# A change to a kernel

A Trainium2 kernel in raw Bass. Each change is traced through the code before it is run; then its result is given, and at the end why.

## The inputs

From the reference program:

~~~python
D_MODEL = 1024
BATCH = 1
SEQ = 256
DEPTH = 2
DEC_BATCH = 8
DEC_SEQ = 1
PAST_LEN = 2048
PAGE_SIZE = 128
N_EVEN = (DEPTH + 1) // 2
N_ODD = DEPTH // 2
MIX_WIDTH = D_MODEL
HG_HEADS = 4
HG_DK = 128
HG_DV = MIX_WIDTH // 2 // HG_HEADS
GLA_HEADS = 4
GLA_DV = MIX_WIDTH // 2 // GLA_HEADS
GLA_DK = GLA_DV // 2
GLA_RANK = 16
GLA_GATE_NORM = 16.0
ML_HEADS = 4
ML_DV = MIX_WIDTH // ML_HEADS
ML_DK = ML_DV // 2
CONV_W = 4
ML_QK = 2 * ML_HEADS * ML_DK
D_FF_DENSE = 2816
D_FF_EXPERT = 3584
N_EXPERTS = 8
TOP_K = 2
CHUNK = 64
EPS = 1e-5
ALPHA = (2.0 * DEPTH) ** 0.25
BETA = (8.0 * DEPTH) ** -0.25
EVEN_WIDTHS = (HG_HEADS * HG_DK, HG_HEADS * HG_DK, HG_HEADS * HG_DV, HG_HEADS * HG_DV,
               GLA_HEADS * GLA_DK, GLA_HEADS * GLA_DK, GLA_HEADS * GLA_DV, GLA_HEADS * GLA_DV,
               GLA_RANK)
EVEN_IN = (2 * HG_HEADS * HG_DK + 2 * HG_HEADS * HG_DV + 2 * GLA_HEADS * GLA_DK
           + 2 * GLA_HEADS * GLA_DV + GLA_RANK)
F32 = jnp.float32
~~~

The reference program's inputs, by name, type and shape:

~~~text
x_prompt: float32 [1, 256, 1024]
x_sample: float32 [8, 1, 1024]
state_hgrn: float32 [1, 8, 4, 128, 128]
state_gla: float32 [1, 8, 4, 64, 128]
state_mlstm_C: float32 [1, 8, 4, 128, 256]
state_mlstm_n: float32 [1, 8, 4, 128]
state_mlstm_m: float32 [1, 8, 4]
state_mlstm_conv: float32 [1, 8, 3, 1024]
w_in_even: float32 [1, 1024, 3600]
hg_lower_bounds: float32 [2, 512]
w_gk: float32 [1, 16, 256]
b_gk: float32 [1, 256]
gn_hg: float32 [1, 128]
gn_gla: float32 [1, 128]
w_out_even: float32 [1, 1024, 1024]
w1_dense: float32 [1, 1024, 2816]
w3_dense: float32 [1, 1024, 2816]
w2_dense: float32 [1, 2816, 1024]
w_in_odd: float32 [1, 1024, 3080]
b_gate_odd: float32 [1, 8]
conv_w: float32 [1, 4, 1024]
conv_b: float32 [1, 1024]
hn_w: float32 [1, 1024]
w_out_odd: float32 [1, 1024, 1024]
w_router: float32 [1, 1024, 8]
w1_moe: float32 [1, 8, 1024, 3584]
w3_moe: float32 [1, 8, 1024, 3584]
w2_moe: float32 [1, 8, 3584, 1024]
ln1_g: float32 [2, 1024]
ln1_b: float32 [2, 1024]
ln2_g: float32 [2, 1024]
ln2_b: float32 [2, 1024]
~~~

## The kernel

This version passes the check below. Parts that the changes do not touch are left out, as marked.

~~~python
import concourse.bass as bass
from concourse import mybir
from contextlib import ExitStack
import numpy as np
F32 = mybir.dt.float32
F32R = mybir.dt.float32r
I32 = mybir.dt.int32
U32 = mybir.dt.uint32
ALU = mybir.AluOpType
ACT = mybir.ActivationFunctionType
AX = mybir.AxisListType
P = 128
D = 1024
KD = D // P
NP_ = 256
NS = 8
N = NP_ + NS
# ... lines 18 to 23 left out
GPAIR = GL // 2
# ... lines 25 to 28 left out
RANK = 16
FD = 2816 // P
MH = 4
# ... lines 32 to 34 left out
NE = 8
# ... lines 36 to 39 left out
RING = 4
# ... lines 41 to 43 left out
NSPLIT = 4
# ... lines 45 to 64 left out
SLOT = 3072
IN0 = [*range(0, 4), *range(20, 24), *range(4, 8), 16, 17, *range(24, 28), 18, 19, *range(12, 16), *range(8, 12)]
# ... lines 67 to 84 left out
NVEC = _at
# ... lines 86 to 90 left out
NCON = _at
def bc(ap, shape):
    return ap.to_broadcast(list(shape))
def decoder_step(nc, A):
    ctx = ExitStack()
    with ctx:
        filled = [SBUF_LOW]
        def sb(name, shape, dt=F32):
            filled[0] += -(-int(np.prod(shape[1:])) * 4 // 32) * 32
            assert filled[0] <= ARENA_AT, (name, filled[0], ARENA_AT)
            return ctx.enter_context(nc.sbuf_tensor(name, shape, dt))
# ... lines 102 to 104 left out
        def sem(name):
            return ctx.enter_context(nc.semaphore(name))
        ring = sb("ring", [P, RING, SLOT])
        con = sb("con", [P, NCON])
        whi, wlo = sb("whi", [P, NSPLIT, D], F32R), sb("wlo", [P, NSPLIT, D], F32R)
        high, low = sb("high", [P, KD * N], F32R), sb("low", [P, KD * N], F32R)
        Xh, Xl = (t[:, :].rearrange("p (k n) -> p k n", k=KD) for t in (high, low))
        xgh, xgl = (t[:, 0:KD * CAP].rearrange("p (k n) -> p k n", k=KD) for t in (high, low))
        hTh, hTl = (t[:, KD * CAP:KD * CAP + 2 * BLK].rearrange("p (b f n) -> p b f n", b=2, f=4) for t in (high, low))
        vec = sb("vec", [P, NVEC])
        wgr = sb("wgr", [P, KD, RANK])
        wgate = sb("wgate", [P, KD, 2 * MH])
        wrout = sb("wrout", [P, KD, NE])
        wgk = sb("wgk", [RANK, GPAIR * P])
        bgate = sb("bgate", [MH, 2])
        m0 = sb("m0", [MH, NS])
        X = sb("X", [P, KD, N])
# ... lines 122 to 128 left out
        bank = [ctx.enter_context(nc.psum_tensor(f"bank{b}", [P, 512], F32))[:, :] for b in range(8)]
# ... lines 130 to 155 left out
        S = region(KT * P).rearrange("p (j n) -> p j n", j=KT)
# ... lines 157 to 170 left out
        vrow = gate0[0:NS].rearrange("p j n -> p (j n)")[:, 0:D]
        vb = arena[:, VB_AT:VB_AT + NS * KT * P].rearrange("p (b j n) -> p b j n", b=NS, j=KT)
        vrows = nc.dram_tensor("vrows", (NS, D), F32).ap()
        first_h = in_arena("first_h", [P, 2 * HAHEAD * N], F32R, VB_AT)[:, :].rearrange("p (i f n) -> p i f n", i=2, f=HAHEAD)
        def hidden_parts(f):
            return (first_h[:, 0, f, :], first_h[:, 1, f, :]) if f < HAHEAD else (Xh[:, f % KD, :], Xl[:, f % KD, :])
# ... lines 177 to 182 left out
        Xin = [(Xh, Xl), (Yh, Yl)] + [(Xh, Xl)] * 3
# ... lines 184 to 194 left out
        vrow1 = ucsg[0:NS, 0:D]
# ... lines 196 to 199 left out
        vtokf = region(2 * D)
# ... lines 201 to 206 left out
        vb1 = [qkf[:, 0:D], qkf[:, D:2 * D], vtokf[:, 0:D], vtokf[:, D:2 * D], arena[:, DK_AT:DK_AT + D],
               arena[:, DK_AT + D:DK_AT + 2 * D], ogf[:, 0:D], ogf[:, D:2 * D]]
# ... lines 209 to 232 left out
        xtok = region(3 * D).rearrange("p (t n) -> p t n", t=3)
        sE = region(BLK)
        hb = region(BLK)
        xrow = region(D)
# ... lines 237 to 255 left out
        yh = in_arena("yh", [P, D], F32R, -(-cur[0] // 8) * 8)
        yl = in_arena("yl", [P, D], F32R, -(-cur[0] // 8) * 8 + D)
        GT = in_arena("GT", [P, N], F32R, -(-cur[0] // 8) * 8 + 2 * D)
# ... lines 259 to 261 left out
        xrows = nc.dram_tensor("xrows", (N + 1, D), F32).ap()
        idx = sb("idx", [P, 3, 8], U32)
        nmore = sb("nmore", [1, 1], I32)
# ... lines 265 to 275 stand in the diff
        gla_u_ready, gla_l_ready = sem("gla_u_ready"), sem("gla_l_ready")
# ... lines 277 to 283 stand in the diff
                                                                  sem("rstd_ready"), sem("scaled"), sem("x_ready"))
        part_ready, shift_ready, based, shifted = sem("part_ready"), sem("shift_ready"), sem("based"), sem("shifted")
        sqsum_ready, meansq_ready, var_ready, dsum_ready = (sem("sqsum_ready"), sem("meansq_ready"), sem("var_ready"),
# ... lines 287 to 290 left out
                                                              sem("qk_ready"), sem("og_ready"))
        lgi_ready, lga_ready, lgl_ready, rows_ready, exprow_ready = (sem("lgi_ready"), sem("lga_ready"), sem("lgl_ready"),
                                                                     sem("rows_ready"), sem("exprow_ready"))
# ... lines 294 to 300 stand in the diff
        xtok_ready, route1, route2, sel_ready, more_ready = (sem("xtok_ready"), sem("route1"), sem("route2"),
                                                             sem("sel_ready"), sem("more_ready"))
        racc_ready = sem("racc_ready")
# ... lines 304 to 317 left out
        for s in range(0, 28, 2):
            assert IN0[s + 1] == IN0[s] + 1
            loads.append(("w_in0", IN0[s], 2))
# ... lines 321 to 329 left out
        LS = {(n, i): s for s, (n, i, _) in enumerate(loads)}
        NL = len(loads)
# ... lines 332 to 339 left out
        for s in range(28):
            jobs += [("z", IN0[s])] + behind.get(s, [])
# ... lines 342 to 360 left out
        tiles = [(LS[("w_in0", IN0[s - s % 2])], s % 2, ("z", IN0[s])) for s in range(28)]
        tiles += [(LS[("w_out0", i - i % 3)], i % 3, ("mix", 0, i)) for i in range(KD)]
        T13 = len(tiles)
        tiles += [(LS[("w13", f)], i, (n, f)) for f in range(FD) for i, n in enumerate(("h1", "h3"))]
        T2 = len(tiles)
        tiles += [(LS[("w2", f - f % 3)], f % 3, ("w2", f)) for f in range(FD)]
        TIN1 = len(tiles)
        tiles += [(LS[("w_in1", l[0])], m, ("y", i)) for l in IN1_LOADS for m, i in enumerate(l)]
        TOUT1 = len(tiles)
        tiles += [(LS[("w_out1", i - i % 3)], i % 3, ("mix", 2, i)) for i in range(KD)]
        TOUT0, NT = 28, len(tiles)
        last_tile = {load: n for n, (load, _, _) in enumerate(tiles)}
# ... lines 373 to 375 left out
        def shift_bank(n):
            return bank[J[("mix", n, 1)] % 8]
# ... lines 378 to 380 left out
        def wait_slot_used(eng, load):
            eng.wait_ge(low_ready, last_tile[load] + 1)
        def wait_tile_used(eng, g):
            name = tiles[g][2]
# ... lines 385 to 395 left out
        def see(eng, name):
            eng.wait_ge(psum_ready, J[name] + 1)
            return bank[J[name] % 8]
# ... lines 399 to 415 left out
                self.n += 1
            def wait(self):
                self.eng.wait_ge(self.s, self.n)
# ... lines 419 to 426 stand in the diff
                    wait_slot_used(sp, s - RING)
                width = A[name].shape[2]
# ... lines 429 to 435 stand in the diff
                    if first and f < RING:
                        wait_slot_used(sp, NL + f - RING)
                    else:
                        sp.wait_ge(wlo_ready, job * GPJ + 3 * (f - RING + 1))
                    sp.dma_start(ring[:, (NL + f) % RING, :],
                                 A["w_moe"][bass.ds(row0 + f, 1)].rearrange("t p f -> p (t f)"))\
                      .then_inc(slot_loaded[(NL + f) % RING], 16)
            expert(0, 0, first=True)
            with sp.Fori(1, NE) as e:
                expert(e, e * FE)
            sp.wait_ge(more_ready, 1)
            more = sp.value_load(nmore[0:1, 0:1], min_val=0, max_val=MAXPASS - 1)
            with sp.If(more > 0):
                with sp.Fori(1, more + 1) as p:
                    with sp.Fori(0, NE) as e:
                        expert(p * NE + e, e * FE)
        @block.tensor
        def _(pe):
            at = [0]
            def job(name):
                assert jobs[at[0]] == name, (jobs[at[0]], name)
                n = at[0]
                at[0] += 1
                if n >= 8:
                    pe.wait_ge(bank_free[n % 8], n // 8)
                return bank[n % 8]
            def done(ins):
                ins.then_inc(psum_ready, 1)
# ... lines 464 to 471 left out
            def projection(first, last, stage):
                for g in range(first, last):
                    out = job(tiles[g][2])[:, 0:N]
                    pe.wait_ge(low_ready, g + 1)
                    for n, c in enumerate(OUT0_ORDER if stage == 1 else range(KD)):
                        if g == first:
                            pe.wait_ge(xl_ready, KD * stage + n + 1)
                        w = slice(c * P, (c + 1) * P)
                        hi, lo = Xin[stage]
                        mm = split_product(out, whi[:, g % NSPLIT, w], wlo[:, g % NSPLIT, w], hi[:, c, :], lo[:, c, :],
                                           n == 0, n == KD - 1)
                    done(mm)
            def spin(out, times, stationary, moving):
                for _ in range(times):
                    pe.matmul(out, stationary, moving, start=True, stop=True)
            def spin_on_tile(out, times, g):
                spin(out, times, whi[:, g % NSPLIT, 0:P], whi[:, g % NSPLIT, P:P + N])
            def projection_by_inputs(first, last, stage):
                outs = [job(tiles[g][2])[:, 0:N] for g in range(first, last)]
                pe.wait_ge(low_ready, last)
                n = stage - 2
                spin_on_tile(outs[0], 6, first)
                pe.wait_ge(var_ready, n + 1)
                spin_on_tile(outs[0], 5, first)
                pe.wait_ge(rstd_ready, n + 1)
                spin_on_tile(outs[0], 5, first)
                hi, lo = Xin[stage]
                for c in range(KD):
                    w = slice(c * P, (c + 1) * P)
                    pe.wait_ge(xh_ready, KD * stage + c + 1)
                    for g, out in zip(range(first, last), outs):
                        pe.matmul(out, whi[:, g % NSPLIT, w], hi[:, c, :], start=(c == 0), stop=False)
                        pe.matmul(out, wlo[:, g % NSPLIT, w], hi[:, c, :], start=False, stop=False)
                    pe.wait_ge(xl_ready, KD * stage + c + 1)
                    for g, out in zip(range(first, last), outs):
# ... lines 507 to 519 stand in the diff
                out = job(("kt", m))
                for i in range(4):
                    j, a = 2 * m + i // 2, i % 2
                    mm = pe.transpose(out[:, i * P:(i + 1) * P], k0[:, j, a * P:(a + 1) * P], ident)
# ... lines 524 to 538 left out
            def scores(part, pair):
                out = job((part, pair))
                j0, j1 = (0, HG) if part == "sch" else (HG, KT)
                first = heads_of(j0)[0]
                for c in (2 * pair, 2 * pair + 1):
                    lo = CH * (c % 2)
                    t = slice(c * CH, (c + 1) * CH)
                    for j in range(j0, j1):
                        h0, h1_ = heads_of(j)
                        mm = pe.matmul(out[lo:lo + CH, (h0 - first) * CH:(h1_ - first) * CH], k0[:, j, t], q0[:, h0:h1_, t],
# ... lines 549 to 566 left out
            def outputs(part, c):
                lo, a = CH * (c % 2), c // 2
                j0, j1 = (0, HG) if part == "oh" else (HG, KT)
                first = heads_of(j0)[0]
                out = job((part, c))
                for j in range(j0, j1):
                    h0, h1_ = heads_of(j)
                    if c:
                        pe.matmul(out[:, (h0 - first) * CH:(h1_ - first) * CH], Sp[c - 1][:, j, :],
                                  q0[:, h0:h1_, c * CH:(c + 1) * CH], start=True, stop=False)
                    for h in range(h0, h1_):
                        mm = pe.matmul(out[:, (h - first) * CH:(h - first + 1) * CH], vtok0[lo:lo + CH, h, a, :],
# ... lines 579 to 645 left out
            pe.wait_ge(sph_ready, 1)
# ... lines 647 to 651 left out
            pe.wait_ge(sph_ready, 2)
# ... lines 653 to 678 left out
            pe.wait_ge(spg_ready, 1)
# ... lines 680 to 683 left out
            pe.wait_ge(spg_ready, 2)
            outputs("og", 3)
            for h in range(HG):
                square_sum(h)
            projection(24, 25, 0)
            for h in range(HG, HV):
# ... lines 690 to 696 stand in the diff
                    mm = pe.matmul(shift_bank(n)[:, 0:N], part[:], R[:, k, :], start=(k == 0), stop=(k == 1))
                mm.then_inc(shift_ready, 1)
            def centred_sum(n, k):
                pe.wait_ge(r_ready, KD * n + k + 1)
                return pe.matmul(bank[J[("mean", n)] % 8][:, 0:N], ones, R[:, k, :], start=(n == 1 and k == 2),
                                 stop=(k == KD - 1))
            def square_sum_of(n, k, start=False, stop=False):
                pe.wait_ge(sq_ready, squares_at(n, k))
                return pe.matmul(bank[J[("var", n)] % 8][:, 0:N], ones, SQ[:, k, :], start=start, stop=stop)
# ... lines 706 to 711 left out
            def out_projection(first, stage, n):
                if n == 2:
                    pe.wait_ge(low_ready, first + 1)
# ... lines 715 to 724 stand in the diff
                g = first + KD - 1
                out = job(tiles[g][2])[:, 0:N]
                open_sums(n)
                open_square_sums(n)
                pe.wait_ge(low_ready, g + 1)
                hi, lo = Xin[stage]
                for i, c in enumerate(OUT0_ORDER if stage == 1 else range(KD)):
                    w = slice(c * P, (c + 1) * P)
                    mm = split_product(out, whi[:, g % NSPLIT, w], wlo[:, g % NSPLIT, w], hi[:, c, :], lo[:, c, :],
                                       i == 0, i == KD - 1)
                    if i == 5:
                        pe.wait_ge(dsum_ready, n // 2 + 1)
                        pe.matmul(bank[J[("mean", n)] % 8][:, 0:N], ones, SQ[:, 7, :], start=True, stop=False)
                done(mm)
                pe.wait_ge(sqsum_ready, n + 1)
                pe.matmul(bank[J[("var", n)] % 8][:, 0:N], ones, SQ[:, 0, :], start=True, stop=False)
                done(centred_sum(n, 7))
                done(square_sum_of(n, 7, stop=True))
            def layernorm():
                for k in range(KD):
                    pe.wait_ge(r_ready, KD * 3 + k + 1)
                    mm = pe.matmul(bank[0][:, 0:N], ones, R[:, k, :], start=(k == 0), stop=(k == KD - 1))
                mm.then_inc(psum_ready, 1)
                for k in range(KD):
                    pe.wait_ge(sq_ready, KD * 3 + k + 1)
                    mm = pe.matmul(bank[1][:, 0:N], ones, SQ[:, k, :], start=(k == 0), stop=(k == KD - 1))
# ... lines 751 to 755 left out
            for f in range(FD - 2):
                g = T2 + f
                pe.wait_ge(low_ready, g + 1)
                pe.wait_ge(hl_ready, f + 1)
                for j in range(KD):
                    if f == 0:
                        outs.append(job(("mix", 1, j))[:, 0:N])
                    w = slice(j * P, (j + 1) * P)
                    mm = split_product(outs[j], whi[:, g % NSPLIT, w], wlo[:, g % NSPLIT, w], *hidden_parts(f),
                                       f == 0, False)
                mm.then_inc(w2_used, 1)
            pe.wait_ge(low_ready, T2 + FD)
            pe.wait_ge(hl_ready, FD)
            for j in range(KD):
                w = slice(j * P, (j + 1) * P)
                for f in range(FD - 2, FD):
                    g = T2 + f
                    mm = split_product(outs[j], whi[:, g % NSPLIT, w], wlo[:, g % NSPLIT, w], *hidden_parts(f),
# ... lines 774 to 789 left out
            for k in range(2):
                mm = pe.matmul(bank[J[("var", 1)] % 8][:, 0:N], ones, SQ[:, k, :], start=False, stop=(k == 1))
            done(mm)
            def gate_logits():
                pe.wait_ge(x_ready, 2 * KD)
                out = job("gg")
                for c in range(KD):
                    for i in range(2):
                        mm = pe.matmul(out[32 * i:32 * i + MH, 0:N], wgate[:, c, i * MH:(i + 1) * MH], X[:, c, :],
# ... lines 799 to 876 left out
            def sample_sum():
                pe.wait_ge(qn_ready, 1)
# ... lines 879 to 987 left out
            def pick(j, b=SLOT_BANK):
                pe.wait_ge(g_ready, j + 1)
                for t, (_, n) in enumerate(TT):
                    mm = pe.matmul(bank[b][:, 0:2], G[0:n, t, :], picked[0:n, t, :], start=(t == 0), stop=(t == 2))
                mm.then_inc(slot_psum, 1)
            def gather_first():
                pe.wait_ge(g_ready, 1)
                pe.wait_ge(xtok_ready, 6)
                for k in range(KD):
                    for t, (_, n) in enumerate(TT):
                        mm = pe.matmul(bank[GATHER_BANK[k // 4]][:, (k % 4) * P:(k % 4 + 1) * P], xtok[0:n, t, k * P:(k + 1) * P],
# ... lines 999 to 1001 left out
            def gather(j):
                pe.wait_ge(row_loaded, j * 16)
                for k in range(KD):
                    mm = pe.transpose(bank[GATHER_BANK[k // 4]][:, (k % 4) * P:(k % 4 + 1) * P], xrow[:, k * P:(k + 1) * P], ident)
                    if k % 4 == 3:
                        mm.then_inc(xg_psum, 1)
            def granule(j, g):
                pe.wait_ge(wlo_ready, j * GPJ + (g + 1))
                return whi[:, g % NSPLIT, :], wlo[:, g % NSPLIT, :]
            def hidden(j, b, first=0, last=KD // 2):
# ... lines 1012 to 1014 left out
                for kp in range(first, last):
                    for i in range(2):
                        g = g0_ + 2 * kp + i
                        wh, wl = granule(j, g)
                        for kk in range(2):
                            k = 2 * kp + kk
                            c = slice(kk * BLK, (kk + 1) * BLK)
                            mm = split_product(bank[2 * (b % 2) + i], xgh[:, k, :], xgl[:, k, :], wh[:, c], wl[:, c],
# ... lines 1023 to 1026 left out
            def turn(j, b):
                pe.wait_ge(hb_ready, j * NBLK + (b + 1))
                for i in range(4):
                    mm = pe.transpose(bank[TURN_BANK][:, i * P:(i + 1) * P], hb[:, i * P:(i + 1) * P], ident)
                mm.then_inc(t_psum, 1)
            def down(j, b, first=0, end=8):
                if first == 0:
# ... lines 1034 to 1037 left out
                for step in range(first, end):
                    f, a = step // 2, step % 2
                    wh, wl = granule(j, W2_AT[b] + f)
                    c = slice(a * BLK, (a + 1) * BLK)
                    mm = split_product(bank[4 + a], hTh[:, b % 2, f, :], hTl[:, b % 2, f, :], wh[:, c], wl[:, c],
# ... lines 1043 to 1047 left out
            def scatter(j, last):
                for k in range(KD):
# ... lines 1050 to 1057 left out
                    out, y = bank[SCATTER_BANK[k]][:, 0:N], slice(k * P, (k + 1) * P)
# ... lines 1059 to 1083 left out
            spin(bank[spare_bank][:, 0:N], 10, Xh[:, 0, 0:P], Xh[:, 1, :])
            for b in range(8):
                wait_bank(b)
            spin(bank[spare_bank][:, 0:N], 6, Xh[:, 0, 0:P], Xh[:, 1, :])
# ... lines 1088 to 1095 left out
                expert(j)
            expert(more * NE + (NE - 1), last=True)
            layernorm()
        @block.scalar
# ... lines 1100 to 1127 stand in the diff
                return A_(out, see(act, name)[0:rows, 0:n], func, **kw)
            for h in range(HG):
                round_tile(h + NSPLIT)
                take(("z", h), g0[:, h, :], ACT.Sigmoid).then_inc(sig_ready, 1)
# ... lines 1132 to 1134 left out
            act.dma_start(state[:, 0:6144], A["state0"]).then_inc(state0_loaded, 16)
# ... lines 1136 to 1143 left out
            def take_values(s):
                i = IN0[s]
# ... lines 1146 to 1149 left out
            def take_gate(s):
                i = IN0[s]
# ... lines 1152 to 1156 left out
            def take_query(j):
                z = see(act, ("z", GQ + j))
                for i in range(2):
                    r = slice(GLA_DK * i, GLA_DK * (i + 1))
# ... lines 1161 to 1269 left out
            def deviation(n):
                see(act, ("mean", n))
                act.wait_ge(sqsum_ready, n + 1)
                A_(SQ[:, 2, :], bank[J[("mean", n)] % 8][:, 0:N], ACT.Square, scale=1.0 / D).then_inc(meansq_ready, 1)
# ... lines 1274 to 1276 left out
            def gained(n, k):
                act.wait_ge(scaled, scaled_at(n, k))
                gain, shift = vec_(LN_OF[n][0], k), vec_(LN_OF[n][1], k)
                if n < 2:
                    A_(Xh[:, k, :], R[:, k, :], ACT.Identity, scale=gain, bias=shift).then_inc(xh_ready, 1)
                A_(X[:, k, :], R[:, k, :], ACT.Identity, scale=gain, bias=shift).then_inc(x_ready, 1)
# ... lines 1283 to 1329 left out
            act.dma_start(us[:, :, 0:3, :].rearrange("p j r b -> p j (r b)"), A["conv0"]).then_inc(conv_loaded, 16)
            act.dma_start(n0, A["n0"]).then_inc(conv_loaded, 16)
            act.dma_start(state[:, 0:8192], A["state1"]).then_inc(state1_loaded, 16)
# ... lines 1333 to 1390 left out
            def head_scale(h):
                own.settle(take(("hv", h), hsq[:, 2 * h, 0:NP_], ACT.Ln, n=NP_, scale=1.0 / MDV, bias=eps))
                act.nop().then_inc(freed(("hv", h)), 1)
                A_(hsq[:, 2 * h, 0:NP_], hsq[:, 2 * h, 0:NP_], ACT.Exp, scale=-0.5).then_inc(hstd_ready, 1)
            def scaled_states(b):
# ... lines 1396 to 1398 left out
                act.nop().then_inc(kv_ready, 1)
# ... lines 1400 to 1501 left out
            A_(stds, stds, ACT.Exp, scale=-0.5).then_inc(stds_ready, 1)
# ... lines 1503 to 1506 left out
            for h in range(MH):
                act.wait_ge(y1_ready, h + 1)
# ... lines 1509 to 1524 left out
            def round_granule(j, g, first=False):
                s = NL + g // 3
                if g % 3 == 0:
                    act.wait_ge(slot_loaded[s % RING], 16 * (s // RING + 1) + j * (16 * FE // RING))
                if not first:
                    act.wait_ge(granule_used, j * GPJ + (g + 1))
                A_(whi[:, g % NSPLIT, :], ring[:, s % RING, (g % 3) * D:(g % 3 + 1) * D], ACT.Copy).then_inc(whi_ready, 1)
# ... lines 1532 to 1535 left out
            act.wait_ge(cnew_ready, NS)
# ... lines 1537 to 1547 left out
            for g in range(NSPLIT):
                round_granule(0, g, first=True)
            def take_gathered(j):
                for a in range(2):
                    act.wait_ge(xg_psum, j * 2 + (a + 1))
                    A_(xgh[:, 4 * a:4 * a + 4, :].rearrange("p k n -> p (k n)"), bank[GATHER_BANK[a]], ACT.Copy)\
                        .then_inc(xgh_ready, 1)
            def expert(j, last=False):
                nc.scalar.preload_act_table_set("silu_and_others")
                for g in range(AHEAD, GPJ):
                    round_granule(j, g)
                    if g in SILU_AT:
                        b = SILU_AT[g]
                        act.wait_ge(granule_used, j * GPJ + (W13_AT[b] + 8 + NSPLIT))
                        A_(sE, bank[2 * (b % 2)], ACT.Silu).then_inc(silE_ready, 1)
                    if g in TURNED_AT:
                        b = TURNED_AT[g]
                        act.wait_ge(t_psum, j * NBLK + (b + 1))
                        A_(hTh[:, b % 2].rearrange("p f n -> p (f n)"), bank[TURN_BANK], ACT.Copy).then_inc(hTh_ready, 1)
# ... lines 1567 to 1571 left out
                A_(yh[:, 0:BLK], bank[4], ACT.Copy).then_inc(yh_ready, 1)
                act.wait_ge(granule_used, j * GPJ + (GPJ + NSPLIT))
                A_(yh[:, BLK:D], bank[5], ACT.Copy).then_inc(yh_ready, 1)
# ... lines 1575 to 1591 left out
            own.settle(A_(nm[:], bank[1][:, 0:N], ACT.Ln, scale=1.0 / D, bias=eps))
            A_(nm[:], nm[:], ACT.Exp, scale=-0.5).then_inc(rstd_ready, 1)
            for k in range(KD):
                act.wait_ge(scaled, len(SCALE_PARTS) * 3 + k + 1)
                A_(X[:, k, :], R[:, k, :], ACT.Identity, bias=vec_(LN_OF[3][1], k)).then_inc(x_ready, 1)
        @block.vector
        def _(dve):
            own = Own(dve, dve_own)
            V = nc.vector
            def rest_of_input(src, k, stage):
                dve.wait_ge(xh_ready, KD * stage + (OUT0_ORDER.index(k) if stage == 1 else k) + 1)
                hi, lo = Xin[stage]
                V.tensor_tensor(lo[:, k, :], src[:, k, :], hi[:, k, :].bitcast(F32), ALU.subtract).then_inc(xl_ready, 1)
            def rest_of_tiles(first, last):
                for g in range(first, last):
                    load, part, _ = tiles[g]
                    dve.wait_ge(high_ready, g + 1)
                    V.tensor_tensor(wlo[:, g % NSPLIT, :], ring[:, load % RING, part * D:(part + 1) * D],
                                    whi[:, g % NSPLIT, :].bitcast(F32), ALU.subtract).then_inc(low_ready, 1)
# ... lines 1611 to 1617 stand in the diff
            rest_of_tiles(4, 8)
            for j in range(GPAIR):
                own.settle(V.tensor_scalar(glt[:, 0, j, :], see(dve, ("glag", j))[:, 0:N], vec_("bgk", j), None, ALU.add))
# ... lines 1621 to 1659 left out
            def advance(c, part):
# ... lines 1661 to 1667 left out
                if c >= 2:
                    dve.wait_ge(sph_ready if part == "u0" else spg_ready, c - 1)
                V.tensor_tensor(S[:, j0:j1, :], Sp[c - 1][:, j0:j1, :], u, ALU.add).then_inc(freed((part, c)), 1)
                wait_taken(dve, (part, c))
                if c < NC - 1:
                    V.tensor_tensor(Sp[c][:, j0:j1, :], S[:, j0:j1, :], f, ALU.mult)\
                     .then_inc(sph_ready if part == "u0" else spg_ready, 1)
# ... lines 1675 to 1684 left out
            def take_sample_outputs_h(s):
                wait_taken(dve, "qkh")
                cols = slice(4 * s, 4 * s + 4)
# ... lines 1688 to 1700 left out
            dve.wait_ge(scan_mask_loaded, 16)
# ... lines 1702 to 1834 left out
            def rest_of_x(n, k):
                dve.wait_ge(xh_ready, KD * (n + 2) + k + 1)
                dve.wait_ge(x_ready, KD * n + k + 1)
                V.tensor_tensor(Xl[:, k, :], X[:, k, :], Xh[:, k, :].bitcast(F32), ALU.subtract).then_inc(xl_ready, 1)
# ... lines 1839 to 1998 left out
            def normed1(h):
                dve.wait_ge(hstd_ready, h + 1)
# ... lines 2001 to 2009 left out
            def gated_samples1(h):
# ... lines 2011 to 2013 left out
                dve.nop().then_inc(y1_ready, 1)
# ... lines 2015 to 2021 left out
            def sample_sums():
# ... lines 2023 to 2029 left out
                dve.nop().then_inc(qn_ready, 1)
# ... lines 2031 to 2053 left out
            def normed_samples():
                dve.wait_ge(stds_ready, 1)
# ... lines 2056 to 2058 left out
            def new_sample_state(b, first, n):
                dve.wait_ge(vb1_loaded[b], 16)
                dve.wait_ge(kv_ready, b + 1)
# ... lines 2062 to 2064 left out
                if first + n == MH:
                    own.wait()
                    dve.nop().then_inc(cnew_ready, 1)
# ... lines 2068 to 2187 left out
            def rest_of_granule(j, g):
                s = NL + g // 3
                dve.wait_ge(whi_ready, j * GPJ + (g + 1))
                V.tensor_tensor(wlo[:, g % NSPLIT, :], ring[:, s % RING, (g % 3) * D:(g % 3 + 1) * D],
                                whi[:, g % NSPLIT, :].bitcast(F32), ALU.subtract).then_inc(wlo_ready, 1)
# ... lines 2193 to 2227 left out
            own.start(V.tensor_reduce(mcnt[:, 0:1], see(dve, "rank")[:, 3 * NE:4 * NE], AX.X, ALU.max))
# ... lines 2229 to 2250 left out
            def row_numbers(j, b=SLOT_BANK):
                dve.wait_ge(slot_psum, j + 1)
                V.tensor_copy(slotn, bank[b][:, 0:2]).then_inc(slot_ready, 1)
                V.tensor_scalar(row_at[:], bank[b][:, 0:1], float(N), None, ALU.add).then_inc(row_ready, 1)
# ... lines 2255 to 2259 left out
            def split_gathered(j):
                for a in range(2):
                    dve.wait_ge(xgh_ready, j * 2 + (a + 1))
                    V.tensor_tensor(xgl[:, 4 * a:4 * a + 4, :].rearrange("p k n -> p (k n)"), bank[GATHER_BANK[a]],
# ... lines 2264 to 2276 left out
            own.settle(V.tensor_scalar(R[:], X[:], ALPHA, None, ALU.mult))
# ... lines 2278 to 2281 left out
            def rest_of_y(j, a):
                dve.wait_ge(yh_ready, j * 2 + (a + 1))
                cols = slice(a * BLK, (a + 1) * BLK)
                V.tensor_tensor(yl[:, cols], bank[4 + a], yh[:, cols].bitcast(F32), ALU.subtract).then_inc(yl_ready, 1)
            def expert(j, last=False):
                slots(j)
                for g in range(AHEAD, GPJ):
                    rest_of_granule(j, g)
                    if g in SILU_AT:
                        b = SILU_AT[g]
                        dve.wait_ge(silE_ready, j * NBLK + (b + 1))
                        V.scalar_tensor_tensor(out=hb, in0=sE, scalar=slot[:, 1:2], in1=bank[2 * (b % 2) + 1],
                                               op0=ALU.mult, op1=ALU.mult).then_inc(hb_ready, 1)
                    if g in TURNED_AT:
                        b = TURNED_AT[g]
                        dve.wait_ge(hTh_ready, j * NBLK + (b + 1))
                        V.tensor_tensor(hTl[:, b % 2].rearrange("p f n -> p (f n)"), bank[TURN_BANK],
# ... lines 2299 to 2313 left out
                for k in range(KD):
                    dve.wait_ge(sc_psum, j * KD + (k + 1))
                    V.tensor_tensor(R[:, k, :], R[:, k, :], bank[SCATTER_BANK[k]][:, 0:N], ALU.add)\
# ... lines 2317 to 2324 left out
            for i in range(KD // 2):
                pair = R[:, 2 * i:2 * i + 2, :]
                V.scalar_tensor_tensor(out=pair, in0=bc(bank[0][:, 0:N].unsqueeze(1), [P, 2, N]), scalar=-1.0 / D, in1=pair,
# ... lines 2328 to 2332 left out
                                       op0=ALU.mult, op1=ALU.mult).then_inc(scaled, 1)
            dve.wait_ge(x_ready, KD * 4)
            dve.nop().then_inc(out_ready, 1)
# ... lines 2336 to 2349 stand in the diff
            pool.wait_ge(vrow_ready, 1)
            pool.dma_start(vrows, vrow).then_inc(vrow_stored, 16)
            pool.wait_ge(s_final, 2)
            pool.dma_start(A["o_state0p"], S).then_inc(stored0, 16)
            pool.wait_ge(vrow_stored, 16)
            pool.wait_ge(psum_ready, J[("mix", 0, KD - 1)] + 1)
            wide = vrows[:, HG * P:D].rearrange("b (j i n) -> b j i n", j=GPAIR, i=2)
            pool.dma_start(vb[:, :, 0:HG, :].rearrange("p b j n -> p b (j n)"), bc(vrows[:, 0:HG * P].unsqueeze(0), [P, NS, HG * P]))\
                .then_inc(vb_loaded, 16)
            for i in range(2):
                r = slice(GLA_DK * i, GLA_DK * (i + 1))
# ... lines 2361 to 2363 left out
            pool.dma_start(A["o_state0s"], state[:, 0:6144]).then_inc(stored0, 16)
            pool.wait_ge(tap_ready, 3 * KD)
            with nc.allow_non_contiguous_dma(reason="three columns of each row"):
                pool.dma_start(A["o_convp"], tail).then_inc(stored1, 16)
                pool.dma_start(A["o_convs"], us[:, :, 1:4, :].rearrange("p j r b -> p j (r b)")).then_inc(stored1, 16)
                pool.wait_ge(rows_ready, 1)
                pool.dma_start(A["o_m"], rows[:, 4, NP_ - 1:N]).then_inc(stored1, 16)
            for h in range(MH - 1):
                pool.wait_ge(cout_ready, h + 1)
                pool.dma_start(A["o_Cp"][:, h], Cout[:, h % 2, :]).then_inc(cp_stored[h], 16)
            pool.wait_ge(qn_ready, 1)
            pool.dma_start(A["o_ns"], n0).then_inc(stored1, 16)
# ... lines 2376 to 2378 left out
            for b in range(NS):
                if b == 2:
                    pool.wait_ge(psum_ready, J[("C", MH - 1)] + 1)
                if b == 6:
                    pool.wait_ge(cout_ready, MH)
                    pool.dma_start(A["o_Cp"][:, MH - 1], Cout[:, (MH - 1) % 2, :]).then_inc(cp_stored[MH - 1], 16)
                    pool.wait_ge(xl_ready, 5 * KD)
                pool.dma_start(vb1[b], bc(vrows[b:b + 1], [P, D])).then_inc(vb1_loaded[b], 16)
            pool.wait_ge(cnew_ready, NS)
            pool.dma_start(A["o_Cs"], state[:, 0:8192]).then_inc(stored, 16)
# ... lines 2389 to 2401 left out
            pool.dma_start(A["o_y"], X[:]).then_inc(stored, 16)
# ... lines 2403 to 2415 left out
def _constants():
# ... lines 2417 to 2423 left out
    con = np.concatenate([np.asarray(parts[n], np.float32) for n in CON], 1)
# ... lines 2425 to 2427 left out
    return con, np.ascontiguousarray(np.broadcast_to(mask.reshape(1, -1), (P, KT * N)))
def _layout(i):
# ... lines 2430 to 2436 left out
    a["w_in0"] = np.concatenate([_tiles(t) for t in (hf, hq, hg, gg, gk, gq, hi, gv)], 0)
    a["w_gr"] = gr.reshape(KD, P, RANK).transpose(1, 0, 2)
    a["w_gk"] = i["w_gk"][0]
    a["w_out0"] = _tiles(i["w_out_even"][0])
    a["w13"] = np.concatenate([_tiles(i["w1_dense"][0]), _tiles(i["w3_dense"][0])], 2)
    a["w2"] = i["w2_dense"][0].reshape(FD, P, D)
    w = i["w_in_odd"][0]
    a["w_in1"] = _tiles(w[:, :3 * D])
    a["w_gate"] = w[:, 3 * D:].reshape(KD, P, 2 * MH).transpose(1, 0, 2)
    a["w_out1"] = _tiles(i["w_out_odd"][0])
    a["w_router"] = i["w_router"][0].reshape(KD, P, NE).transpose(1, 0, 2)
    def up(w):
        return w.reshape(NE, KD // 2, 2, P, NBLK, BLK).transpose(0, 4, 1, 3, 2, 5).reshape(NE, NBLK, KD // 2, P, D)
    parts = {"w1": up(i["w1_moe"][0]), "w3": up(i["w3_moe"][0]), "w2": i["w2_moe"][0].reshape(NE, NBLK, BLK // P, P, D)}
    moe = np.empty((NE, FE, P, 3, D), np.float32)
    for g, (name, b, c) in enumerate(ORDER):
        moe[:, g // 3, :, g % 3] = parts[name][:, b, c]
    a["w_moe"] = moe.reshape(NE * FE, P, 3 * D)
# ... lines 2455 to 2461 left out
    a["vec"] = np.concatenate([_columns(v[n]) for n in VEC], 1)
    a["b_gate"] = i["b_gate_odd"][0].reshape(2, MH).T
# ... lines 2464 to 2472 left out
def kernel(**inputs):
# ... lines 2474 to 2477 left out
    A = {n: nc.dram_tensor(f"in_{n}", t.shape, mybir.dt.from_np(t.dtype), kind="ExternalInput").ap()
         for n, t in arrays.items()}
    for n, shape in _OUT.items():
        A[n] = nc.dram_tensor(n, shape, F32, kind="ExternalOutput").ap()
# ... lines 2482 to 2485 left out
    sp = o["o_state0p"]
# ... lines 2487 to 2501 left out
~~~

## The check

Each version is built for the chip and then run in the instruction-level simulator with its race detector on. The run must end, and the outputs must be finite and agree with the reference within bounds. A version can fail by a data race, a semaphore race, a deadlock, NaN or inf, wrong values, a read of memory that it has not written, or a refusal by the build. The simulator fills memory that was never written with NaN and refuses most reads of bytes that still belong to an earlier tile. The race detector takes semaphore waits and drains, with what follows from them, as order. Queue order serves between TensorE's matmuls and transposes, except in the row-tile case below; on another engine it does not order a compute instruction's write after an earlier compute instruction's read, whatever the distance. It also counts as data races, when nothing orders them, two engines on one PSUM bank and 32-partition quadrant, reads included; two matmuls from different row tiles of one tiling mode into one bank and quadrant; and two Pool instructions in which different Q7 cores both read or both write the same 16 partitions, the cores being counted from each operand's start partition. A wait on an engine's compute instruction covers its earlier compute instructions. Most reads of SBUF or PSUM bytes last written under another tensor's name are refused, padding included.

## Change 1, to the kernel above

~~~diff
--- before.py
+++ after.py
@@ -265,11 +265,12 @@
         slot_loaded = [sem(f"slot_loaded{i}") for i in range(RING)]
         high_ready, low_ready = sem("high_ready"), sem("low_ready")
         xh_ready, xl_ready = sem("xh_ready"), sem("xl_ready")
-        x_loaded, small_loaded, scan_mask_loaded = sem("x_loaded"), sem("small_loaded"), sem("scan_mask_loaded")
+        x_loaded, small_loaded, scan_mask_loaded = [sem(f"x_loaded{i}") for i in range(2)], sem("small_loaded"), sem("scan_mask_loaded")
+        first_tile_loaded, spun = sem("first_tile_loaded"), sem("spun")
         state0_loaded, state1_loaded, conv_loaded = sem("state0_loaded"), sem("state1_loaded"), sem("conv_loaded")
         psum_ready = sem("psum_ready")
         bank_free = [sem(f"bank_free{b}") for b in range(8)]
-        act_own, dve_own, pool_own = sem("act_own"), sem("dve_own"), sem("pool_own")
+        act_own, dve_own = sem("act_own"), sem("dve_own")
         q_zeroed = sem("q_zeroed")
         lb_diff_ready, lb_ready = sem("lb_diff_ready"), sem("lb_ready")
         sig_ready, lbc_ready, lnf_ready = sem("sig_ready"), sem("lbc_ready"), sem("lnf_ready")
@@ -277,7 +278,7 @@
         dist_ready, expd_ready, expnd_ready = sem("dist_ready"), sem("expd_ready"), sem("expnd_ready")
         qp_ready, kp_ready, ks_ready, qsg_ready = sem("qp_ready"), sem("kp_ready"), sem("ks_ready"), sem("qsg_ready")
         vrow_ready, vrow_stored, vb_loaded = sem("vrow_ready"), sem("vrow_stored"), sem("vb_loaded")
-        sph_ready, spg_ready, vq_ready = sem("sph_ready"), sem("spg_ready"), sem("vq_ready")
+        sph_ready, spg_ready = sem("sph_ready"), sem("spg_ready")
         snew_ready, s_final = sem("snew_ready"), sem("s_final")
         osq_ready, rms_ready, on_ready, y_ready = sem("osq_ready"), sem("rms_ready"), sem("on_ready"), sem("y_ready")
         r_ready, centred, sq_ready, rstd_ready, scaled, x_ready = (sem("r_ready"), sem("centred"), sem("sq_ready"),
@@ -294,7 +295,7 @@
         arg_ready, decay_ready, p1_ready = sem("arg_ready"), sem("decay_ready"), sem("p1_ready")
         kw_ready, h1_ready, dabs_ready = sem("kw_ready"), sem("h1_ready"), sem("dabs_ready")
         vrow1_ready, vrow1_stored, vb1_loaded = sem("vrow1_ready"), sem("vrow1_stored"), [sem(f"vb1_loaded{b}") for b in range(NS)]
-        fwb_ready, qn_ready, kv_ready, cnew_ready = sem("fwb_ready"), sem("qn_ready"), sem("kv_ready"), sem("cnew_ready")
+        qn_ready, kv_ready, cnew_ready = sem("qn_ready"), sem("kv_ready"), sem("cnew_ready")
         cout_ready, hs_ready, hcs_ready, hssq_ready, stds_ready = (sem("cout_ready"), sem("hs_ready"), sem("hcs_ready"),
                                                                    sem("hssq_ready"), sem("stds_ready"))
         hc_ready, hsq_ready, hstd_ready, y1_ready = sem("hc_ready"), sem("hsq_ready"), sem("hstd_ready"), sem("y1_ready")
@@ -419,8 +420,9 @@
         block = ctx.enter_context(nc.Block())
         @block.sync
         def _(sp):
-            sp.dma_start(X[:], A["x"]).then_inc(x_loaded, 16)
-            sp.dma_start(wgr[:], A["w_gr"]).then_inc(x_loaded, 16)
+            for i in range(2):
+                c = slice(KD // 2 * i, KD // 2 * (i + 1))
+                sp.dma_start(X[:, c, :], A["x"][:, c, :]).then_inc(x_loaded[i], 16)
             def load(s):
                 name, i, n = loads[s]
                 if s >= RING:
@@ -429,7 +431,18 @@
                 step = MH if name == "w_in1" and i < MH and n == 2 and i != 2 else 1
                 sp.dma_start(ring[:, s % RING, 0:n * width].rearrange("p (t f) -> p t f", t=n),
                              A[name][i:i + step * (n - 1) + 1:step].rearrange("t p f -> p t f")).then_inc(slot_loaded[s % RING], 16)
-            for s in range(NL):
+            sp.dma_start(ring[:, 0, 0:D], A["w_in0"][IN0[0]]).then_inc(first_tile_loaded, 16)
+            sp.dma_start(ring[:, 0, D:2 * D], A["w_in0"][IN0[1]]).then_inc(slot_loaded[0], 16)
+            load(1)
+            sp.dma_start(con[:], A["con"]).then_inc(small_loaded, 16)
+            sp.dma_start(vec[:], A["vec"]).then_inc(small_loaded, 16)
+            sp.dma_start(wgr[:], A["w_gr"]).then_inc(small_loaded, 16)
+            sp.dma_start(wgk[:], A["w_gk"]).then_inc(small_loaded, 16)
+            sp.dma_start(wgate[:], A["w_gate"]).then_inc(small_loaded, 16)
+            sp.dma_start(wrout[:], A["w_router"]).then_inc(small_loaded, 16)
+            sp.dma_start(bgate[:], A["b_gate"]).then_inc(small_loaded, 16)
+            sp.dma_start(m0[:], A["m0"]).then_inc(small_loaded, 16)
+            for s in range(2, NL):
                 load(s)
             def expert(job, row0, first=False):
                 for f in range(FE):
@@ -507,13 +520,28 @@
                         mm = pe.matmul(out, whi[:, g % NSPLIT, w], lo[:, c, :], start=False, stop=(c == KD - 1))
                         if c == KD - 1:
                             done(mm)
-            projection(0, 1, 0)
-            pe.wait_ge(x_loaded, 32)
+            pe.wait_ge(part_ready, 1)
+            spin_on_tile(bank[0][:, 0:N], 24, NSPLIT - 1)
+            pe.nop().then_inc(spun, 1)
+            out = job(tiles[0][2])[:, 0:N]
+            pe.wait_ge(high_ready, 1)
+            for c in range(KD):
+                pe.wait_ge(xl_ready, c + 1)
+                w = slice(c * P, (c + 1) * P)
+                pe.matmul(out, whi[:, 0, w], Xh[:, c, :], start=(c == 0), stop=False)
+                pe.matmul(out, whi[:, 0, w], Xl[:, c, :], start=False, stop=False)
+            pe.wait_ge(low_ready, 1)
+            for c in range(KD):
+                mm = pe.matmul(out, wlo[:, 0, c * P:(c + 1) * P], Xh[:, c, :], start=False, stop=(c == KD - 1))
+            done(mm)
+            for i in range(2):
+                pe.wait_ge(x_loaded[i], 16)
+            pe.wait_ge(small_loaded, 16 * 8)
             out = job("gr")[0:RANK, 0:N]
             done(product(out, lambda c: wgr[:, c, :], lambda c: X[:, c, :], KD))
             projection(1, 4, 0)
             wait_taken(pe, "gr")
-            pe.wait_ge(small_loaded, 16 * 7)
+            pe.wait_ge(small_loaded, 16 * 8)
             for j in range(GPAIR):
                 done(pe.matmul(job(("glag", j))[:, 0:N], wgk[:, j * P:(j + 1) * P], gr_sb, start=True, stop=True))
             def turned_keys(m):
@@ -690,7 +718,7 @@
                 square_sum(h)
             projection(25, TOUT0, 0)
             def shift_sum(n):
-                pe.wait_ge(part_ready, 1)
+                pe.wait_ge(part_ready, 2)
                 wait_taken(pe, ("mix", n, 1))
                 for k in range(2):
                     pe.wait_ge(r_ready, KD * n + k + 1)
@@ -715,10 +743,8 @@
                     out = bank[J[("mix", 2, 0)] % 8][:, 0:N]
                     pe.wait_ge(bank_free[J[("mix", 2, 0)] % 8], J[("mix", 2, 0)] // 8)
                     spin_on_tile(out, 8, first)
-                    pe.wait_ge(stds_ready, 1)
-                    spin_on_tile(out, 8, first)
-                    pe.wait_ge(y1_ready, 1)
-                    spin_on_tile(out, 5, first)
+                    pe.wait_ge(hstd_ready, MH)
+                    spin_on_tile(out, 3, first)
                 projection(first, first + 3, stage)
                 shift_sum(n)
                 projection(first + 3, first + KD - 1, stage)
@@ -1100,28 +1126,27 @@
         def _(act):
             own = Own(act, act_own)
             A_ = nc.scalar.activation
-            act.dma_start(con[:], A["con"]).then_inc(small_loaded, 16)
-            act.dma_start(vec[:], A["vec"]).then_inc(small_loaded, 16)
-            act.dma_start(wgk[:], A["w_gk"]).then_inc(small_loaded, 16)
-            act.dma_start(wgate[:], A["w_gate"]).then_inc(small_loaded, 16)
-            act.dma_start(wrout[:], A["w_router"]).then_inc(small_loaded, 16)
-            act.dma_start(bgate[:], A["b_gate"]).then_inc(small_loaded, 16)
-            act.dma_start(m0[:], A["m0"]).then_inc(small_loaded, 16)
             def round_input(src, k, to=Xh):
                 A_(to[:, k, :], src[:, k, :], ACT.Copy).then_inc(xh_ready, 1)
             def round_tile(g):
                 load, part, _ = tiles[g]
-                act.wait_ge(slot_loaded[load % RING], 16 * (load // RING + 1))
+                if g == 0:
+                    act.wait_ge(first_tile_loaded, 16)
+                else:
+                    act.wait_ge(slot_loaded[load % RING], 16 * (load // RING + 1))
+                if g == NSPLIT - 1:
+                    act.wait_ge(spun, 1)
                 if g >= NSPLIT:
                     wait_tile_used(act, g - NSPLIT)
                 A_(whi[:, g % NSPLIT, :], ring[:, load % RING, part * D:(part + 1) * D], ACT.Copy).then_inc(high_ready, 1)
-            act.wait_ge(x_loaded, 32)
             for k in range(KD):
+                if k % (KD // 2) == 0:
+                    act.wait_ge(x_loaded[k // (KD // 2)], 16)
                 round_input(X, k)
             for g in range(NSPLIT):
                 round_tile(g)
             act.dma_start(maskf, A["scan_mask"]).then_inc(scan_mask_loaded, 16)
-            act.wait_ge(small_loaded, 16 * 7)
+            act.wait_ge(small_loaded, 16 * 8)
             act.wait_ge(lb_diff_ready, 1)
             A_(lbt[:, 1, :], lbt[:, 0, :], ACT.Sigmoid).then_inc(lb_ready, 1)
             def take(name, out, func, n=N, rows=P, **kw):
@@ -1611,7 +1636,7 @@
             for k in range(KD):
                 rest_of_input(X, k, 0)
             rest_of_tiles(0, NSPLIT)
-            dve.wait_ge(small_loaded, 16 * 7)
+            dve.wait_ge(small_loaded, 16 * 8)
             V.tensor_tensor(lbt[:, 0, :], vec_("lb0", 0, HG), vec_("lb1", 0, HG), ALU.subtract).then_inc(lb_diff_ready, 1)
             dve.wait_ge(lb_ready, 1)
             V.tensor_scalar(lbt[:, 2, :], lbt[:, 1, :], -1.0, 1.0, ALU.mult, ALU.add).then_inc(lbc_ready, 1)
@@ -2336,14 +2361,16 @@
         @block.gpsimd
         def _(pool):
             Pv = nc.gpsimd
+            Pv.memset(whi[:, NSPLIT - 1, 0:P + N].bitcast(F32), 1.0).then_inc(part_ready, 1)
+            pool.wait_ge(part_ready, 1)
             for j in range(GPAIR):
                 Pv.memset(q0[GLA_DK:P, HG + 2 * j, :], 0.0).then_inc(q_zeroed, 1)
                 Pv.memset(q0[0:GLA_DK, HG + 2 * j + 1, :], 0.0).then_inc(q_zeroed, 1)
             pool.wait_ge(q_zeroed, GL)
             Pv.memset(part[:], 1.0 / (2 * P)).then_inc(part_ready, 1)
-            pool.wait_ge(part_ready, 1)
+            pool.wait_ge(part_ready, 2)
             Pv.iota(token[:, 0:1], [[0, 1]], base=0, channel_multiplier=1).then_inc(token_ready, 1)
-            pool.wait_ge(small_loaded, 16 * 7)
+            pool.wait_ge(small_loaded, 16 * 8)
             pool.dma_start(xrows[N:N + 1].rearrange("o (a n) -> o a n", a=KD), bc(con_("neg")[0:1].unsqueeze(1), [1, KD, P]))\
                 .then_inc(zero_stored, 16)
             n = 0
~~~

### Trace

1. Hunks in order.
 - Semaphores: `x_loaded` becomes a list of two; `first_tile_loaded` and `spun` are new; `pool_own`, `vq_ready` and `fwb_ready` go.
 - Sync queue: X in two halves; load 0 split in two; eight small loads here, `wgr` among them.
 - TensorE start: 24 spins on `whi` slot 3 into bank 0, a `nop` on `spun`, tile 0 unrolled by hand, and the `gr` waits changed.
 - `shift_sum`: `part_ready` 2.
 - `out_projection`, n = 2: the spin waits change to `hstd_ready`.
 - ScalarE: its small DMAs are removed; new waits in `round_tile` and before `round_input`.
 - VectorE: the `small_loaded` count becomes 128.
 - Pool: a memset of `whi` slot 3, and the `part_ready` counts shift.

2. Semaphore total. One extra `x_loaded`, plus `first_tile_loaded` and `spun`, makes +3; three names go. The net is 0, so the budget is not touched. No printed line uses a removed name. Uses on left-out lines cannot be judged.

3. X halves. KD = 8, so the halves are chunks 0:4 and 4:8. ScalarE waits `x_loaded[0]` at k = 0 and `x_loaded[1]` at k = 4, before reading each half. VectorE reads `src[:, k, :]` only after `xh_ready` k+1, which follows those waits. TensorE reads X for `gr` after both waits of 16. Each semaphore has a single DMA, so no partial count can satisfy a wait.

4. Split load 0. `IN0[0]` is 0 and `IN0[1]` is 1. The first DMA writes ring slot 0, columns 0:1024, and raises `first_tile_loaded` to 16. The second writes 1024:2048 and raises `slot_loaded[0]` to 16. `round_tile(0)` waits on the first semaphore and reads part 0. `round_tile(1)` has load 0, part 1, and waits `slot_loaded[0]` >= 16. Tiles 2 and 3 use load 1 and wait `slot_loaded[1]` >= 16. Could load 4's increment fill tile 1's wait? Load 4 goes to slot 0 and waits for `low_ready` >= 2, hence after tile 1 was rounded. The next total is 32, the count that `16 * (load // RING + 1)` expects. VectorE reads the ring after `high_ready`, which carries the load waits along. Later loads keep their counts.

5. Small loads. They are con, vec, wgr, wgk, wgate, wrout, bgate and m0: eight DMAs, 128 in total. TensorE waits 128 twice, and ScalarE, VectorE and Pool wait 128 each. A full total cannot be met by a subset. `wgr` is read after TensorE's first such wait. The sync queue has no wait before them, since loads 0 to 3 skip `wait_slot_used`, so nothing can block there.

6. Pool memset. It writes `whi[:, 3, 0:392]`, since P + N = 128 + 264. The spins read `whi[:, 3, 0:128]` and `[128:392]`, all inside those bytes and under the same tensor name. TensorE waits `part_ready` >= 1 first. Pool itself waits 1 before the q0 memsets and before the second increment, so value 1 means only the `whi` memset. `part` is written at value 2, and both Pool's `iota` and TensorE's `shift_sum` now wait 2. The memset writes through an F32 view and the matmul reads F32R. The Trainium skill does not state a producer rule for that pair; 1.0 is a plain value.

7. Tile 0 by hand. The spins write `bank[0][:, 0:264]` with start=True, then `job` returns bank 0 as job 0 with no wait. All of these are TensorE writes over the full row range, so queue order serves. `high_ready` >= 1 covers `whi[:, 0]`. `xl_ready` c+1 covers Xl, and through VectorE's own wait on `xh_ready` also Xh. At c = 0 start=True opens the group and the second product adds. At c = 7 nothing closes it. After `low_ready` >= 1 eight `wlo` products follow, and stop falls on c = 7. The three products match those visible in `projection_by_inputs`. One `done` follows, so `psum_ready` rises once for one job. `projection(1, 4, 0)` continues with tiles 1 to 3.

8. Deadlock around `spun`. TensorE's spins need only the Pool memset, which waits for nothing. ScalarE stops before tile 3 until `spun` is 1; by then tiles 0 to 2 are rounded. TensorE reaches `spun` before it needs any rounded tile. No cycle exists.

9. Does `spun` order the spins' reads before ScalarE overwrites slot 3? The reader is `spin_on_tile(bank[0][:, 0:N], 24, NSPLIT - 1)`. None of its 24 matmuls carries an increment. The next line is `pe.nop().then_inc(spun, 1)`. ScalarE at g = 3 does `act.wait_ge(spun, 1)` and then writes `whi[:, 3, :]`, overlapping columns 0:392. The Trainium skill's PSUM page says that a nop is a sequencer instruction: the sequencer waits only until earlier instructions are dispatched, so a trailing nop's increment is no completion signal. It names exactly a matmul followed by an incrementing nop. With a 64-deep TensorE queue, 24 spins can still be queued when `spun` rises.

10. Is there another ordering path? ScalarE's tiles 0 to 3 take no `wait_tile_used`. Its waits before g = 3 are `x_loaded`, `first_tile_loaded`, `slot_loaded[0]`, `slot_loaded[1]` and `spun`. None but `spun` comes from TensorE. The first TensorE completion, `done(mm)` for tile 0, is not waited on by ScalarE before that write. The Pool memset itself is ordered, because the nop follows TensorE's wait on `part_ready`; the matmul reads are not. The spin outputs are discarded, so values do not suffer, but the accesses conflict.

11. Does the existing code treat nops as completion? In `new_sample_state`, `own.wait()` stands directly before `dve.nop().then_inc(cnew_ready, 1)`, and `head_scale` settles before its nop. Both wait for the work itself first. The new TensorE nop has no such wait. The check's sentence that a wait on an engine's compute instruction covers its earlier compute instructions could extend to a nop; that is the remaining doubt.

12. `out_projection`, n = 2. `hstd_ready` rises once per `head_scale`, so MH = 4 is reachable once all four heads are scaled. The spins read `whi` of tile `first`, covered by `low_ready` >= first + 1, and write a bank guarded by `bank_free`. The removed waits on `stds_ready` and `y1_ready` fed only spins; `projection` keeps its own waits on `xl_ready`. This closes.

13. Weighing: counts, slots and accumulation all close. The one access left open is TensorE's 24 reads of `whi` slot 3 against ScalarE's rounding of tile 3, joined only by a sequencer nop. It holds on every schedule as an unordered pair if the detector follows the rule for nops. The forecast is a data race in SBUF, with a fair chance that the detector lets the nop cover the matmuls.

Verdict before the run: it fails with a data race (chance of passing: 47 in 100).

### Result

The version failed with a data race.

~~~text
RaceCondition: Single-core race (core 0)
WRITE(whi) without proper synchronization with prior op READ(whi) which is PE instruction #24, but this WRITE is only synchronized with PE instructions through #0.
Prior Instruction I-876 :  PE Matmult out=[dt.float32@bank0_set:[[512, 128], [1, 264]]] in=[dt.float32r@whi_set+3200:[[4096, 128], [1, 264]], dt.float32r@whi_set+3072:[[4096, 128], [1, 128]]] start_tensor_calc=True stop_tensor_calc=True tile_size=(128, 128) tile_position=(0, 0) 
Current Instruction I-7426 : ACT Activation wait:S[spun]>=1 out=[dt.float32r@whi_set+3072:[[4096, 128], [1, 1024]]] in=[dt.float32@ring_set+4096:[[12288, 128], [1, 1024]], 0, 1, 0] func=ActivationFunctionType.Copy  update:S[high_ready]++1
~~~

## Trying a fix

Steps 9 and 10 found it: `I-876` reads `whi_set+3072` and `+3200`, slot 3; `I-7426`, which waits `spun`, writes +3072. `pe.nop()` covers PE only through #0, not #24. The increment must ride on the last spin matmul, whose completion covers the earlier ones.

~~~diff
--- before.py
+++ after.py
@@ -522,6 +522,7 @@
                             done(mm)
             pe.wait_ge(part_ready, 1)
-            spin_on_tile(bank[0][:, 0:N], 24, NSPLIT - 1)
-            pe.nop().then_inc(spun, 1)
+            spin_on_tile(bank[0][:, 0:N], 23, NSPLIT - 1)
+            pe.matmul(bank[0][:, 0:N], whi[:, NSPLIT - 1, 0:P], whi[:, NSPLIT - 1, P:P + N], start=True, stop=True)\
+              .then_inc(spun, 1)
             out = job(tiles[0][2])[:, 0:N]
             pe.wait_ge(high_ready, 1)
~~~

The total stays at 24 spins, and `spun` now rises when the 24th completes, so ScalarE's write of slot 3 follows all their reads and, through TensorE's wait on `part_ready`, the Pool memset. ScalarE still waits on nothing that needs tile 3, so no cycle appears. Semaphore and space totals are unchanged. The risk left is a later fault that the first one hid, such as a left-out user of `part_ready` or an order lost with the `stds_ready` wait. Chance of passing: 88 in 100.

The patched version passed the check.

The run confirms that an increment on the 24th spin matmul orders all the spins' reads before ScalarE's write; the patched version was not run on a chip. The patch cures the fault and gives up nothing of the change: the 24 spins and the `spun` wait stay. Returning the last matmul from `spin` through `spin_on_tile` would serve as well. The word "must" before the patch is too strong: an increment on a drain placed after the spins would also follow their completion. The form with a drain was not run. The hunks for the halves of X, the small loads and `hstd_ready` passed only together, and no run tested one alone.

## Why change 1 failed

The Trainium skill's PSUM page gives the rule: an increment attached to an engine instruction fires on its completion, while one on a trailing nop does not. Before the change no printed line read or wrote `whi` slot 3 ahead of tile 3's rounding, so that first write needed no wait on TensorE.

On a chip the same order is missing, so the write can overtake the reads. The spin results are discarded: tile 0's first product starts with `start=(c == 0)` over the same `[:, 0:N]` of bank 0. By the printed code a lost race would spoil only unused values; not run.

The trace in hindsight. The forecast was right, and by the real cause. Steps 9 and 10 decided it, and both hold. The result settles step 11's doubt: the checker does not let a nop's increment cover earlier engine instructions when no wait for their completion and no explicit drain stands before the nop. Step 13's condition on the detector is settled the same way. The patched version keeps the F32 memset read as F32R of step 6, so that doubt closes for the check too. Step 2 left uses of the removed semaphore names on left-out lines open; the failing version was built and run, so the build met none.

To carry over. When a semaphore guards reuse of a buffer that an engine reads, check that the increment sits on the last reading instruction, on a later engine instruction of the same engine, or on a drain after it. An increment on a nop serves only where a wait for the reads' completion, or an explicit drain, stands before the nop.
